# A change to a kernel

A Trainium2 kernel in Tile. Each change is traced through the code before it is run; then its result is given, and at the end why.

## The inputs

From the reference program:

~~~python
D_MODEL = 1024
BATCH = 1
SEQ = 256
DEPTH = 2
HEAD_DIM = 64
ROPE_DIM = HEAD_DIM // 4
ROPE_THETA = 500000.0
Q_BLOCK = 128
LN_EPS = 1e-5
DIFF_HEADS = 4
NSA_HEADS = 8
NSA_KV_HEADS = 2
NSA_CMP_LEN = 32
NSA_CMP_STRIDE = 16
NSA_CMP_HIDDEN = 256
NSA_SEL_LEN = 64
NSA_TOPK = 8
NSA_WINDOW = 512
NSA_Q_BLOCK = 64
NSA_N_BRANCH = 3
NSA_BIG = 1e4
NEG = -1e30
FOX_HEADS = D_MODEL // HEAD_DIM
FOX_WIDTH = FOX_HEADS * HEAD_DIM
D_FF = 4 * D_MODEL
ALPHA = (2 * DEPTH) ** 0.25
BETA = (8 * DEPTH) ** -0.25
N_EVEN = (DEPTH + 1) // 2
N_ODD = DEPTH // 2
DIFF_QK = DIFF_HEADS * 2 * HEAD_DIM
DIFF_V = DIFF_HEADS * 2 * HEAD_DIM
NSA_Q = NSA_HEADS * HEAD_DIM
NSA_KV = NSA_KV_HEADS * HEAD_DIM
EVEN_SPLITS = (DIFF_QK, DIFF_QK, DIFF_V, NSA_Q, NSA_KV, NSA_KV, NSA_KV, NSA_KV, NSA_KV, NSA_KV, NSA_HEADS * NSA_N_BRANCH)
EVEN_COLS = sum(EVEN_SPLITS)
EVEN_MIX = DIFF_V + NSA_Q
ODD_SPLITS = (FOX_WIDTH, FOX_WIDTH, FOX_WIDTH, FOX_HEADS)
ODD_COLS = sum(ODD_SPLITS)
DEPTH_2 = 1
def setup_inputs(seed=0):
    out = dict(first_inputs(seed))
    for name, value in second_inputs(seed + 1).items():
        if name != "x":
            out[name + "_2"] = value
    return out
def setup_inputs(seed=0):
    import zlib
    import numpy as np
    out = dict(_drawn_inputs(seed))
    spreads = {}
    factors = {'diff_subln': 3.785,
     'nsa_pe': 3.171,
     'nsa_cmp_b1': 5.353,
     'norm1_g_2': 2.817,
     'attn_sink_2': 64.0}
    for name, (base, spread) in spreads.items():
        noise = np.random.default_rng([zlib.crc32(name.encode()), seed]).standard_normal(out[name].shape)
        drawn = base * np.exp(spread * noise) if base else spread * noise
        out[name] = __import__('jax').numpy.asarray(drawn.astype(out[name].dtype))
    for name, factor in factors.items():
        out[name] = (out[name] * factor).astype(out[name].dtype)
    return out
~~~

## The kernel

This version passes the check below. Parts that the changes do not touch are left out, as marked.

~~~python
import math
from contextlib import ExitStack
import numpy as np
import concourse.bass as bass
import concourse.tile as tile
from concourse import mybir
from concourse._compat import with_exitstack
F32 = mybir.dt.float32
F32R = mybir.dt.float32r
BF16 = mybir.dt.bfloat16
I32 = mybir.dt.int32
AF = mybir.ActivationFunctionType
ALU = mybir.AluOpType
AX = mybir.AxisListType
P = 128
S = 256
D = 1024
ALPHA = 4.0 ** 0.25
NEG = -1e30
NE = 64
def constants():
    c = {}
# ... lines 23 to 33 left out
    col = np.tile(np.arange(64), 4).astype(np.float32)
# ... lines 35 to 47 left out
    U = (np.arange(S)[:, None] <= np.arange(S)[None]).astype(np.float32)
# ... lines 49 to 63 left out
def tile_net(ctx: ExitStack, tc: tile.TileContext, a, out, dbg=None):
    nc = tc.nc
    te, ve, se, ge, sy = nc.tensor, nc.vector, nc.scalar, nc.gpsimd, nc.sync
    x_in = a["x"][0]
    def dump(name, ap):
        if dbg and name in dbg:
            sy.dma_start(dbg[name], ap)
    def bc(ap, *shape):
        return ap.to_broadcast(list(shape))
    cp = ctx.enter_context(tc.tile_pool(name="cp", bufs=1))
    PSUM = bass.MemoryType.PSUM
    pmm = ctx.enter_context(tc.tile_pool(name="pmm", bufs=2, space=PSUM))
    ptp = ctx.enter_context(tc.tile_pool(name="ptp", bufs=2, space=PSUM))
    sm = ctx.enter_context(tc.tile_pool(name="sm", bufs=4))
    xp = ctx.enter_context(tc.tile_pool(name="xp", bufs=2))
    cur = {}
    def ps(tag):
        pool = {"mm": pmm, "tp": ptp}.get(tag) or cur[tag]
        return pool.tile([P, 512], F32, tag=tag, name="ps_" + tag)
    class psum_phase:
        def __init__(self, **tags):
            self.tags = tags
        def __enter__(self):
            self.es = ExitStack()
            cur.clear()
            for t, n in self.tags.items():
                cur[t] = self.es.enter_context(tc.tile_pool(name="p" + t, bufs=n, space=PSUM))
        def __exit__(self, *e):
            self.es.close()
    ident = cp.tile([P, P], F32, name="ident")
    ge.memset(ident, 0.0)
    ge.affine_select(out=ident, in_=ident, compare_op=ALU.not_equal, fill=1.0, base=0,
                     pattern=[[-1, P]], channel_multiplier=1)
    identb = cp.tile([P, P], BF16, name="identb")
    ve.tensor_copy(identb, ident)
    eps5 = cp.tile([P, 2], F32, name="eps5")
    ve.memset(eps5[:, 0:1], 1e-5)
    ve.memset(eps5[:, 1:2], 1e-6)
    x = xp.tile([P, 2, D], F32, tag="x", name="x0")
    for tb in range(2):
        sy.dma_start(x[:, tb], x_in[tb * P:(tb + 1) * P, :])
    def const(name, shape, src=None):
        t = cp.tile(shape, F32, name="c_" + name)
        sy.dma_start(t, a[name] if src is None else src)
        return t
# ... lines 109 to 113 left out
    maskb = cp.tile([P, 2, P], BF16, name="maskb")
    ve.tensor_copy(maskb, masks)
    dense = ctx.enter_context(ExitStack())
    xtp = dense.enter_context(tc.tile_pool(name="xtp", bufs=1))
    raw = dense.enter_context(tc.tile_pool(name="raw", bufs=5))
    hlp = dense.enter_context(tc.tile_pool(name="hlp", bufs=4))
    def load(src, k, n):
        t = raw.tile([P, k, n], F32, tag="raw", name="raw")
        sy.dma_start(t, src)
        return t
    def split(v, k, n):
        h = hlp.tile([P, k, n], F32R, tag="wh", name="wh")
        l = hlp.tile([P, k, n], F32R, tag="wl", name="wl")
        se.activation(h, v, AF.Copy)
        ve.tensor_tensor(l, v, h.bitcast(F32), op=ALU.subtract)
        return h, l
    def mm3(o, xh, xl, wh, wl, start, stop):
        te.matmul(o, xh, wh, start=start, stop=False, skip_group_check=True)
        te.matmul(o, xl, wh, start=False, stop=False, skip_group_check=True)
        te.matmul(o, xh, wl, start=False, stop=stop, skip_group_check=True)
# ... lines 134 to 146 left out
    def split_T(xx, xh, xl):
        for tb in range(2):
            for q in range(2):
                b = ps("tp")
                for j in range(4):
                    te.transpose(b[:, j * P:(j + 1) * P], xx[:, tb, (4 * q + j) * P:(4 * q + j + 1) * P], ident)
                hv = xh[:, 4 * q:4 * q + 4, tb * P:(tb + 1) * P]
                bv = b.rearrange("p (j t) -> p j t", j=4)
                se.activation(hv, bv, AF.Copy)
                ve.tensor_tensor(xl[:, 4 * q:4 * q + 4, tb * P:(tb + 1) * P], bv, hv.bitcast(F32), op=ALU.subtract)
    def xT_tiles():
        xh = xtp.tile([P, 8, S], F32R, tag="xh", name="xh")
        xl = xtp.tile([P, 8, S], F32R, tag="xl", name="xl")
        return xh, xl
    lns = ctx.enter_context(ExitStack())
    lnp = lns.enter_context(tc.tile_pool(name="lnp", bufs=1))
    def load_ln(layer, i):
        g = lnp.tile([P, D], F32, tag="lng", name="lng")
        b = lnp.tile([P, D], F32, tag="lnb", name="lnb")
        sy.dma_start(g, bc(a["ln_gain"][layer, i:i + 1, :], P, D))
        sy.dma_start(b, bc(a["ln_bias"][layer, i:i + 1, :], P, D))
        return g, b
    def ln(acc, xx, gb):
        g, b = gb
        y = xp.tile([P, 2, D], F32, tag="x", name="xn")
        for tb in range(2):
            st = sm.tile([P, 2, 6], F32, tag="st", name="st")
# ... lines 174 to 177 left out
            mv = sm.tile([P, 4], F32, tag="mv", name="mv")
# ... lines 179 to 185 left out
    def mlp(xh, xl, wup, wdn, mp):
        acc = [[ps("acc") for _ in range(2)] for _ in range(2)]
        def up(c):
# ... lines 189 to 202 left out
            hh = mp.tile([P, 4, S], F32R, tag="hh", name="hh")
            hl = mp.tile([P, 4, S], F32R, tag="hl", name="hl")
            for i in range(2):
                rr = mp.tile([P, 512], F32, tag="rr", name="rr")
                sq = mp.tile([P, 512], F32, tag="sq", name="sq")
# ... lines 208 to 212 left out
            return hh, hl
        def down(c, hh, hl):
            for r in range(2):
                r0 = c * 512 + r * 256
                t = load(wdn[r0:r0 + 256, :].rearrange("(k p) f -> p k f", p=P), 2, D)
                for k in range(2):
                    fb = 2 * r + k
                    wh, wl = split(t[:, k, :].rearrange("p (a b) -> p a b", a=2), 2, 512)
                    for tb in range(2):
                        s = slice(tb * P, tb * P + P)
                        for hf in range(2):
                            mm3(acc[tb][hf], hh[:, fb, s], hl[:, fb, s], wh[:, hf, :], wl[:, hf, :],
                                c == 0 and fb == 0, c == 7 and fb == 3)
# ... lines 226 to 232 left out
        return acc
    def out_part(mh, ml, w, hf, r, pt, first, last):
        t = load(w[r * 512:(r + 1) * 512, hf * 512:(hf + 1) * 512].rearrange("(k p) f -> p k f", p=P), 4, 512)
        for h2 in range(2):
            wh, wl = split(t[:, 2 * h2:2 * h2 + 2, :], 2, 512)
            for k in range(2):
                kt = 4 * r + 2 * h2 + k
                for tb in range(2):
                    s = slice(tb * P, tb * P + P)
                    mm3(pt[tb], mh[:, kt, s], ml[:, kt, s], wh[:, k, :], wl[:, k, :],
                        first and h2 == 0 and k == 0, last and h2 == 1 and k == 1)
    def rope16(v, H, tb, ap):
        t = ap.tile([P, 8, 16], F32, tag="ropet", name="ropet")
        r = rope[:, tb]
        ge.tensor_tensor(t[:, :H, 0:8], v[:, :, 8:16], bc(r[:, None, 16:24], P, H, 8), op=ALU.mult)
        ge.tensor_tensor(t[:, :H, 8:16], v[:, :, 0:8], bc(r[:, None, 24:32], P, H, 8), op=ALU.mult)
        ge.tensor_tensor(v[:, :, 0:16], v[:, :, 0:16], bc(r[:, None, 0:16], P, H, 16), op=ALU.mult)
        ge.tensor_tensor(v[:, :, 0:16], v[:, :, 0:16], t[:, :H, :], op=ALU.add)
    def to_T(dst, src, n, tb, eng):
        b = ps("tp")
        for j in range(n):
            te.transpose(b[:, j * P:(j + 1) * P], src[:, j * P:(j + 1) * P], ident)
        bv = b[:, :n * P].rearrange("p (j t) -> p j t", j=n)
        o = dst[:, :, tb * P:(tb + 1) * P]
        if eng is se:
            se.copy(o, bv)
        else:
            ve.tensor_copy(o, bv)
    def scores(q, k0, k1, ap, extra=None):
        pt = ap.tile([P, 2, 384], F32, tag="pt", name="pt")
        l = sm.tile([P, 2, 2], F32, tag="l", name="l")
        m = sm.tile([P, 2, 4], F32, tag="m", name="m")
# ... lines 265 to 281 left out
    def p_T(pv, ap, eng):
        b = ps("tp")
        for j in range(3):
            te.transpose(b[:, j * P:(j + 1) * P], pv[:, j * P:(j + 1) * P], ident)
        t = ap.tile([P, 384], F32, tag="pT", name="pT")
        if eng is se:
            se.copy(t, b[:, :384])
        else:
            ve.tensor_copy(t, b[:, :384])
        return t
    def hl_evac(b, mh, ml):
        se.activation(mh, b, AF.Copy)
        ve.tensor_tensor(ml, b, mh.bitcast(F32), op=ALU.subtract)
    def pv_pair(b, pts, v, start):
        for tb in range(2):
            for h in range(2):
                o = b[h * 64:h * 64 + 64, tb * P:S]
                te.matmul(o, v(h, tb), pts[h][:, tb * S:tb * S + S - tb * P], start=start and tb == 0, stop=False,
                          skip_group_check=True)
    xh, xl = xT_tiles()
    split_T(x, xh, xl)
    W = a["w_in_even"][0]
    def mix_tiles(mixp):
        return (mixp.tile([P, 8, S], F32R, tag="mh", name="mh"), mixp.tile([P, 8, S], F32R, tag="ml", name="ml"))
    with ExitStack() as es:
        mh, ml = mix_tiles(es.enter_context(tc.tile_pool(name="mix0", bufs=1)))
        ap = es.enter_context(tc.tile_pool(name="at0", bufs=2))
        a1 = es.enter_context(tc.tile_pool(name="at0s", bufs=1))
        gb = load_ln(0, 0)
        pe_sb = a1.tile([32, P], F32, name="pe_sb")
        sy.dma_start(pe_sb, a["nsa_pe"][0].rearrange("j (a b) d -> (j a) (b d)", b=2))
        b1_sb = a1.tile([64, 256], F32, name="b1_sb")
        for j in range(2):
            sy.dma_start(b1_sb[32 * j:32 * j + 32, :], bc(a["nsa_cmp_b1"][0, j:j + 1, :], 32, 256))
        w2_sb = a1.tile([P, 2, 2, 64], F32, name="w2_sb")
        sy.dma_start(w2_sb, a["nsa_cmp_w2"][0].rearrange("j (k p) d -> p j k d", p=P))
        lp = a1.tile([P, 256], F32, name="lp")
        sy.dma_start(lp, bc(a["diff_lambda"][0:1].rearrange("o a b -> o (a b)"), P, 256))
        g08 = a1.tile([P, P], F32, name="g08")
        sy.dma_start(g08, bc(a["diff_subln"][0:1, :], P, P))
        ve.tensor_scalar(g08, g08, 0.8, None, op0=ALU.mult)
        lt = sm.tile([P, 2, 64], F32, tag="lt", name="lt", bufs=1)
        lpv = lp.rearrange("p (a b c) -> p a b c", a=2, b=2)
        ve.tensor_mul(lt, lpv[:, :, 0, :], lpv[:, :, 1, :])
        ls = sm.tile([P, 4], F32, tag="ls", name="ls", bufs=1)
# ... lines 327 to 330 left out
        peT = a1.tile([P, 2, 16], F32, name="peT")
# ... lines 332 to 340 left out
        for br in ("s", "w"):
            kT[br] = a1.tile([P, 2, S], F32, name="kT" + br)
            v_sb[br] = a1.tile([P, 2, P], F32, name="v" + br)
        def kv_branch(br, psrc, tb):
            kd = ap.tile([P, 2, 2, 64], F32, tag="kd", name="kd")
            ve.tensor_copy(kd, bc(psrc[:, 0:128].rearrange("p (g d) -> p g d", g=2)[:, :, None, :], P, 2, 2, 64))
            rope16(kd.rearrange("p g e d -> p (g e) d"), 4, tb, ap)
            se.copy(v_sb[br][:, tb, :], psrc[:, 128:256])
            to_T(kT[br], kd.rearrange("p g e d -> p (g e d)"), 2, tb, ve)
        CT = [a1.tile([P, 16, 2, 16], F32, name=f"CT{j}") for j in range(2)]
        ptc = [ps("s") for _ in range(2)]
        for tb in range(2):
            h = ap.tile([P, 4, 2, 64], F32, tag="hc", name="hc")
# ... lines 354 to 370 left out
        gate = a1.tile([P, 2, 24], F32, name="gate")
        for tb in range(2):
            kv_branch("w", c2[tb][:, 0:256], tb)
            se.activation(gate[:, tb], c2[tb][:, 256:280], AF.Exp, scale=-1.0)
        ve.tensor_scalar(gate, gate, 1.0, None, op0=ALU.add)
        ve.reciprocal(gate, gate)
        gv = gate.rearrange("p t (h b) -> p t h b", b=3)
        def qk_chunk(c0, scale, name):
            pt = proj(xh, xl, W, c0, 512)
            T = a1.tile([P, 4, S], F32, name=name)
            for tb in range(2):
                h = ap.tile([P, 8, 64], F32, tag="hq", name="hq")
                se.activation(h.rearrange("p h d -> p (h d)"), pt[tb], AF.Copy, scale=scale)
                rope16(h, 8, tb, ap)
                to_T(T, h.rearrange("p h d -> p (h d)"), 4, tb, ve)
            return T
# ... lines 387 to 394 left out
        hid = a1.tile([64, 256], F32, name="hid")
# ... lines 396 to 400 left out
        hidT = a1.tile([P, 2, 32], F32, name="hidT")
        hidR = a1.tile([P, 2, 2, 4, 16], F32, name="hidR")
        bv = b[:, :128].rearrange("p (k j m) -> p k j m", k=2, j=2)
# ... lines 404 to 413 left out
        vblk = a1.tile([P, 8, 64], F32, name="vblk")
        ve.tensor_tensor(vblk, bc(b2[:, None, 0:64], P, 8, 64), bc(blk[:, :, None], P, 8, 64), op=ALU.mult)
        kcs = a1.tile([32, 2, 64], F32, name="kcs")
        ve.tensor_copy(kcs, bc(b[:32, None, 0:64], 32, 2, 64))
        kct = a1.tile([32, 2, 16], F32, name="kct")
# ... lines 419 to 424 left out
        kcT = a1.tile([P, 32], F32, name="kcT")
        ve.tensor_copy(kcT, b[:, 0:32])
        pcT = a1.tile([P, S], F32, name="pcT")
        for tb in range(2):
# ... lines 429 to 433 left out
            sc = ap.tile([P, 8, 16], F32, tag="scm", name="scm")
            r = sm.tile([P, 2, 8], F32, tag="scr", name="scr")
# ... lines 436 to 448 left out
        def nsa_pair(p):
# ... lines 450 to 453 left out
            for bi, br in ((1, "s"), (2, "w")):
                pt, l = scores(qnT[:, p], kT[br][:, g], kT[br][:, g], ap)
                f = sm.tile([P, 2, 2], F32, tag="f", name="f")
# ... lines 457 to 465 left out
        def diff_head(h, ob, va):
            pt, l = scores(qaT[:, h], kaT[:, h], kaT[:, h], ap)
            f = sm.tile([P, 2, 2], F32, tag="f", name="f")
# ... lines 469 to 483 left out
        va = a1.tile([P, 2, 512], F32, name="va")
        for tb in range(2):
# ... lines 486 to 493 left out
        acc0 = [ps("mm"), ps("mm")]
        out_part(mh, ml, wo, 0, 1, acc0, True, False)
        for qb in range(2):
            sq = ap.tile([P, 512], F32, tag="osq", name="osq")
            se.activation(sq, ob[qb], AF.Square)
            r = sm.tile([P, 4], F32, tag="orr", name="orr")
# ... lines 500 to 502 left out
            on = ap.tile([P, 512], F32, tag="on", name="on")
# ... lines 504 to 512 left out
        if dbg and "mix0" in dbg:
            mt = a1.tile([P, 8, S], F32, name="mt")
            ve.tensor_add(mt, mh.bitcast(F32), ml.bitcast(F32))
            dump("mix0", mt)
        with psum_phase(acc=2):
            out_part(mh, ml, wo, 0, 0, acc0, False, True)
            acc1 = [ps("acc"), ps("acc")]
# ... lines 520 to 525 left out
    def mlp_layer(layer, x):
        gb = load_ln(layer, 1)
        xh, xl = xT_tiles()
        split_T(x, xh, xl)
        with tc.tile_pool(name="mp", bufs=2) as mp, psum_phase(acc=4):
            acc = mlp(xh, xl, a["mlp_w_up"][layer], a["mlp_w_down"][layer], mp)
            return ln(acc, x, gb)
    x = mlp_layer(0, x)
    dump("x2", x)
    if dbg and "stop2" in dbg:
        return
    bp = ctx.enter_context(tc.tile_pool(name="bp", bufs=1, side="right"))
    identr = bp.tile([P, P], F32R, name="identr")
    ve.tensor_copy(identr, ident)
    kTa = bp.tile([P, 2, 512], F32, name="kTa")
    vall = bp.tile([P, 4, P], F32, name="vall")
    nsink = bp.tile([P, 8], F32, name="nsink")
    sy.dma_start(nsink, bc(a["attn_sink_2"][0:1, :], P, 8))
    ve.tensor_scalar(nsink, nsink, -1.0, None, op0=ALU.mult)
    modrow = [bp.tile([P, 512], F32, name=f"mod{g}") for g in range(3)]
    sT = bp.tile([P, 8, 32], F32, name="sT")
    cs = bp.tile([16, 3, P], F32, name="cs")
# ... lines 548 to 557 left out
    def ada(g, wp):
        bt = wp.tile([P, 512], F32, tag="adab", name="adab")
# ... lines 560 to 564 left out
        for kt in range(8):
            t = wp.tile([P, 2048], F32, tag="adaw", name="adaw", bufs=2)
# ... lines 567 to 570 left out
        ve.tensor_tensor(modrow[g], b, bt, op=ALU.add)
    def mod_bcast(which, src, wp):
        g, i0 = which // 2, (which % 2) * 2
        h = wp.tile([P, 512], F32R, tag="mbh", name="mbh")
        l = wp.tile([P, 512], F32R, tag="mbl", name="mbl")
        se.activation(h, modrow[g], AF.Copy)
        ve.tensor_tensor(l, modrow[g], h.bitcast(F32), op=ALU.subtract)
        out = []
        for i in range(2):
            r = 32 * (i0 + i) + src
            e = bc(identr[:, r:r + 1], P, P)
            b = ps("tp")
            te.matmul(b, e, h, start=True, stop=False)
            te.matmul(b, e, l, start=False, stop=True)
            out.append(b)
        return out
    def mod_affine(isc, ish, src, gname, wp):
        A = wp.tile([P, D], F32, tag=f"A{src}", name="A")
        B = wp.tile([P, D], F32, tag=f"B{src}", name="B")
        sy.dma_start(A, bc(a[gname][0:1, :], P, D))
        for i, b in enumerate(mod_bcast(isc, src, wp)):
            s = slice(i * 512, (i + 1) * 512)
            ve.scalar_tensor_tensor(A[:, s], b, 1.0, A[:, s], op0=ALU.add, op1=ALU.mult)
        for i, b in enumerate(mod_bcast(ish, src, wp)):
            se.copy(B[:, i * 512:(i + 1) * 512], b)
        return A, B
    def rms_mod(xx, A, B, hx, wp):
        for tb in range(2):
            scr = wp.tile([P, D], F32, tag="rscr", name="rscr")
            r = sm.tile([P, 2], F32, tag="rms", name="rms")
            se.activation(scr, xx[:, tb], AF.Square, accum_out=r[:, 0:1])
            se.activation(r[:, 0:1], r[:, 0:1], AF.Sqrt, bias=eps5[:, 1:2], scale=1.0 / D)
            ve.reciprocal(r[:, 1:2], r[:, 0:1])
            ve.scalar_tensor_tensor(hx[:, tb], xx[:, tb], r[:, 1:2], A, op0=ALU.mult, op1=ALU.mult)
            ve.tensor_add(hx[:, tb], hx[:, tb], B)
    Wi = a["w_in_2"][0]
    def kv2(pt, slot, rope_fn, wp):
        for tb in range(2):
            kd = wp.tile([P, 2, 2, 64], F32, tag="kd", name="kd")
            ve.tensor_copy(kd, bc(pt[tb][:, 0:128].rearrange("p (g d) -> p g d", g=2)[:, :, None, :], P, 2, 2, 64))
            if rope_fn:
                rope_fn(kd.rearrange("p g e d -> p (g e) d"), 4, tb)
            se.copy(vall[:, 2 * slot + tb, :], pt[tb][:, 128:256])
            to_T(kTa[:, :, slot * S:(slot + 1) * S], kd.rearrange("p g e d -> p (g e d)"), 2, tb, ve)
    with tc.tile_pool(name="cx", bufs=1) as wp, psum_phase(acc=4):
        ada(0, wp)
        A, B = mod_affine(1, 0, 1, "norm1_g_2", wp)
        cx = wp.tile([P, 2, D], F32, name="cx")
        for tb in range(2):
# ... lines 620 to 626 left out
    W = a["w_in_odd"][0]
    with ExitStack() as es:
        mh, ml = mix_tiles(es.enter_context(tc.tile_pool(name="mix1", bufs=1)))
        ap = es.enter_context(tc.tile_pool(name="at1", bufs=2))
        a1 = es.enter_context(tc.tile_pool(name="at1s", bufs=1))
        gb = load_ln(1, 0)
        wf = a1.tile([P, 8, 16], F32, name="wf")
        sy.dma_start(wf, W[:, 3072:3088].rearrange("(k p) f -> p k f", p=P))
        wfh = a1.tile([P, 8, 16], F32R, name="wfh")
        wfl = a1.tile([P, 8, 16], F32R, name="wfl")
        se.activation(wfh, wf, AF.Copy)
        ve.tensor_tensor(wfl, wf, wfh.bitcast(F32), op=ALU.subtract)
        fb = a1.tile([P, 16], F32, name="fb")
        sy.dma_start(fb, bc(a["fox_f_bias"][0:1, :], P, 16))
        cum = a1.tile([P, 2, S], F32, name="cum")
# ... lines 642 to 650 left out
        z = a1.tile([P, 6, 32], F32, name="z")
# ... lines 652 to 666 left out
        for tb in range(2):
            te.matmul(cq[:16, :S], z[:, 5, tb * 16:tb * 16 + 16], cum[:, tb, :], start=tb == 0, stop=tb == 1)
        zero = a1.tile([P, S], F32, name="zero")
        ge.memset(zero, 0.0)
        CK = a1.tile([P, S], F32R, name="CK")
# ... lines 672 to 674 left out
        E = a1.tile([P, 16], F32R, name="E")
        ve.tensor_tensor(E, ident[:, 0:16], ident[:, 32:48], op=ALU.add)
        va = a1.tile([P, 2, D], F32, name="fva")
        fqT = [a1.tile([P, 4, S], F32, name=f"fq{i}") for i in range(2)]
        fkT = [a1.tile([P, 4, S], F32, name=f"fk{i}") for i in range(2)]
        for half in range(2):
            for T, c0, sc_ in ((fqT, 0, 0.125), (fkT, 1024, 1.0)):
                pt = proj(xh, xl, W, c0 + half * 512, 512)
                for tb in range(2):
                    h = ap.tile([P, 512], F32, tag="hq", name="hq")
# ... lines 685 to 689 left out
            for p4 in range(4):
                p = half * 4 + p4
                def extra(b, h):
                    e = bc(E[:, 2 * p + h:2 * p + h + 1], P, P)
                    te.matmul(b[:, 0:P], e, CK[:, 0:P], start=False, stop=False, skip_group_check=True)
                    te.matmul(b[:, P:384], e, CK, start=False, stop=False, skip_group_check=True)
                pt, l = scores(fqT[half][:, p4], fkT[half][:, p4], fkT[half][:, p4], ap, extra)
                f = sm.tile([P, 2, 2], F32, tag="f", name="f")
# ... lines 698 to 707 left out
        acc0 = [ps("mm"), ps("mm")]
        out_part(mh, ml, wo, 0, 0, acc0, True, False)
        pa.__exit__()
        with psum_phase(acc=2):
            out_part(mh, ml, wo, 0, 1, acc0, False, True)
            acc1 = [ps("acc"), ps("acc")]
# ... lines 714 to 717 left out
    with tc.tile_pool(name="ad", bufs=1) as wp:
# ... lines 719 to 725 left out
    with tc.tile_pool(name="hx", bufs=1) as wp:
        A, B = mod_affine(1, 0, 0, "norm1_g_2", wp)
        hx = wp.tile([P, 2, D], F32, name="hx")
# ... lines 729 to 731 left out
    with ExitStack() as es:
        mh, ml = mix_tiles(es.enter_context(tc.tile_pool(name="mix2", bufs=1)))
        ap = es.enter_context(tc.tile_pool(name="at2", bufs=2))
        a1 = es.enter_context(tc.tile_pool(name="at2s", bufs=1))
        pa = psum_phase(s=3, o=1)
        pa.__enter__()
        ropex = a1.tile([P, 2, 64], F32, name="ropex")
        sy.dma_start(ropex, a["ropex"])
        band = a1.tile([P, 2, 4 * S], F32, name="band")
        sy.dma_start(band, a["band"])
        rcnt = a1.tile([P, 4, S], F32, name="rcnt")
        sy.dma_start(rcnt.rearrange("p g t -> p (g t)"), bc(a["rcnt"], P, 4 * S))
        pw = a1.tile([P, 4, P], F32, name="pw")
        sy.dma_start(pw, a["pool_w_2"][0].rearrange("g c d -> c g d"))
        psc = a1.tile([4, P], F32, name="psc")
        sy.dma_start(psc, a["pool_scale_2"][0].rearrange("(g p) -> g p", p=P))
        psT = a1.tile([P, 4], F32, name="psT")
# ... lines 749 to 751 left out
        def ropex_fn(v, H, tb):
# ... lines 753 to 757 left out
            t = ap.tile([P, 2, 8, 2, 16], F32, tag="rx", name="rx")
# ... lines 759 to 765 left out
        qT = a1.tile([P, 4, S], F32, name="qT")
        pt = proj(xh, xl, Wi, 0, 512)
        for tb in range(2):
            h = ap.tile([P, 8, 64], F32, tag="hq", name="hq")
# ... lines 770 to 772 left out
        for p in range(4):
            g = p // 2
            PT = [ap.tile([P, 4, S], F32, tag=f"PT{h}", name="PT") for h in range(2)]
            for qb in range(2):
                bs = [ps("s"), ps("s")]
                m = sm.tile([P, 2], F32, tag="m2", name="m2")
                l = sm.tile([P, 3, 2], F32, tag="l2", name="l2")
                pt = ap.tile([P, 2, 512], F32, tag="pt", name="pt")
# ... lines 781 to 812 left out
        psb = a1.tile([P, 2, 512], F32, name="psb")
        pt = proj(xh, xl, Wi, 768, 512)
        for tb in range(2):
            se.copy(psb[:, tb], pt[tb])
        for g in range(4):
# ... lines 818 to 820 left out
            d = ap.tile([P, S], F32, tag="pd", name="pd")
# ... lines 822 to 827 left out
        wo = a["w_out_2"][0]
        acc0 = [ps("mm"), ps("mm")]
        out_part(mh, ml, wo, 0, 1, acc0, True, False)
        pa.__exit__()
        with psum_phase(acc=2), tc.tile_pool(name="g1p", bufs=1) as gp:
            out_part(mh, ml, wo, 0, 0, acc0, False, True)
            acc1 = [ps("acc"), ps("acc")]
            out_part(mh, ml, wo, 1, 1, acc1, True, False)
            out_part(mh, ml, wo, 1, 0, acc1, False, True)
            G1 = gp.tile([P, D], F32, name="G1")
            for i, b in enumerate(mod_bcast(2, 0, gp)):
                se.copy(G1[:, i * 512:(i + 1) * 512], b)
            x5 = xp.tile([P, 2, D], F32, tag="x", name="x5")
            for tb in range(2):
                for hf in range(2):
                    s = slice(hf * 512, (hf + 1) * 512)
                    ve.tensor_tensor(x5[:, tb, s], (acc0, acc1)[hf][tb], G1[:, s], op=ALU.mult)
                    ve.tensor_add(x5[:, tb, s], x5[:, tb, s], x[:, tb, s])
        x = x5
    moe = ctx.enter_context(ExitStack())
    mo1 = moe.enter_context(tc.tile_pool(name="mo1", bufs=1, side="right"))
    xgh = mo1.tile([P, 2, 8, P], F32R, name="xgh")
    xgl = mo1.tile([P, 2, 8, P], F32R, name="xgl")
    Rr = mo1.tile([P, 2, S], F32R, name="Rr")
    posm = mo1.tile([P, 2, NE], F32, name="posm")
    cnt = mo1.tile([1, 32], I32, name="cnt")
    iota = mo1.tile([P, 4, NE], F32, name="iota")
    ge.iota(iota, pattern=[[NE, 4], [1, NE]], base=0, channel_multiplier=0, allow_small_or_imprecise_dtypes=True)
    G2 = mo1.tile([P, D], F32, name="G2")
    acc_p = moe.enter_context(tc.tile_pool(name="pacc", bufs=4, space=PSUM))
    acc = [[acc_p.tile([P, 512], F32, tag="acc", name="acc") for _ in range(2)] for _ in range(2)]
    with ExitStack() as es:
        a1 = es.enter_context(tc.tile_pool(name="rt", bufs=1))
        A, B = mod_affine(4, 3, 0, "norm2_g_2", a1)
        for i, b in enumerate(mod_bcast(5, 0, a1)):
            se.copy(G2[:, i * 512:(i + 1) * 512], b)
        hx = a1.tile([P, 2, D], F32, name="hx2")
# ... lines 865 to 868 left out
        for tb in range(2):
# ... lines 870 to 872 left out
        wr = a1.tile([P, 8, NE], F32, name="wr")
        sy.dma_start(wr, a["w_router_2"][0].rearrange("(k p) e -> p k e", p=P))
        rb = a1.tile([P, NE], F32, name="rb")
        sy.dma_start(rb, bc(a["router_bias_2"][0:1, :], P, NE))
        wrh = a1.tile([P, 8, NE], F32R, name="wrh")
        wrl = a1.tile([P, 8, NE], F32R, name="wrl")
        se.activation(wrh, wr, AF.Copy)
        ve.tensor_tensor(wrl, wr, wrh.bitcast(F32), op=ALU.subtract)
# ... lines 881 to 886 left out
        sc = a1.tile([P, 2, NE], F32, name="rsc")
        se.activation(sc, lg[:, 0:128].rearrange("p (t e) -> p t e", t=2), AF.Sigmoid)
        bi = a1.tile([P, 2, NE], F32, name="rbi")
        ve.tensor_tensor(bi, sc, bc(rb[:, None, :], P, 2, NE), op=ALU.add)
        bg = bi.rearrange("p t (g e) -> p (t g) e", e=8)
        m = a1.tile([P, 4, 16], F32, name="rm")
        eq = a1.tile([P, 16, 8], F32, name="req")
# ... lines 894 to 901 left out
        gs = a1.tile([P, 2, 16], F32, name="rgs")
# ... lines 903 to 905 left out
        v8 = a1.tile([P, 2, 8], F32, name="rv8")
        gr = a1.tile([P, 2, 16], F32, name="rgr")
        mask = a1.tile([P, 2, NE], F32, name="rmask")
        for tb in range(2):
# ... lines 910 to 915 left out
        for tb in range(2):
            ve.max(out=v8[:, tb], in_=bi[:, tb])
            ve.match_replace(out=mask[:, tb], in_to_replace=v8[:, tb], in_values=bi[:, tb], imm_value=1e30)
        ve.tensor_scalar(mask, mask, 1e30, None, op0=ALU.is_equal)
        gt = a1.tile([P, 2, NE], F32, name="rgt")
        rs = a1.tile([P, 2], F32, name="rrs")
        ve.tensor_tensor(gt, sc, mask, op=ALU.mult)
        ve.tensor_reduce(rs, gt, axis=AX.X, op=ALU.add)
        ve.reciprocal(rs, rs)
        for tb in range(2):
# ... lines 926 to 929 left out
        mkb = a1.tile([P, 2, NE], BF16, name="mkb")
        ve.tensor_copy(mkb, mask)
        tri = a1.tile([P, P], BF16, name="tri")
        ones = a1.tile([P, P], BF16, name="ones")
        ge.memset(ones, 1.0)
        ge.affine_select(out=tri, in_=ones, compare_op=ALU.is_gt, fill=0.0, base=0, pattern=[[1, P]],
                         channel_multiplier=-1)
# ... lines 937 to 943 left out
        ve.tensor_scalar(posm, posm, 1.0, None, op0=ALU.subtract)
        cf = a1.tile([1, 32], F32, name="cf")
        ve.tensor_reduce(cf, pq[:1, 128:192].rearrange("p (a b) -> p a b", b=2), axis=AX.X, op=ALU.max)
        ve.tensor_copy(cnt, cf)
        ap = es.enter_context(tc.tile_pool(name="shp", bufs=2))
# ... lines 949 to 958 left out
        hsh = a1.tile([P, 2, S], F32R, name="hsh")
        hsl = a1.tile([P, 2, S], F32R, name="hsl")
        for tb in range(2):
            sg = ap.tile([P, S], F32, tag="ssg", name="ssg")
# ... lines 963 to 969 left out
        for k in range(2):
            wh, wl = split(t[:, k, :].rearrange("p (a b) -> p a b", a=2), 2, 512)
            for tb in range(2):
                s = slice(tb * P, tb * P + P)
                for hf in range(2):
                    mm3(acc[tb][hf], hsh[:, k, s], hsl[:, k, s], wh[:, hf, :], wl[:, hf, :], k == 0, False)
    dense.close()
    wes = ctx.enter_context(ExitStack())
    wp = wes.enter_context(tc.tile_pool(name="wp", bufs=4))
    mp = wes.enter_context(tc.tile_pool(name="mop", bufs=2))
    def expert_w(e):
        w = wp.tile([P, 2, 8, S], F32, tag="wgu", name="wgu")
        sy.dma_start(w[:, 0], a["w_gate_2"][0, e].rearrange("(p j) f -> p j f", j=8))
        sy.dma_start(w[:, 1], a["w_up_2"][0, e].rearrange("(p j) f -> p j f", j=8))
        d = wp.tile([P, 2, D], F32, tag="wd", name="wd")
        sy.dma_start(d, a["w_down_2"][0, e].rearrange("(p j) f -> p j f", j=2))
        return w, d
    def select(e0, n, r):
        sel = mp.tile([P, 2, n, NE], F32R, tag=f"sel{n}", name="sel", bufs=n // 2)
        for tb in range(2):
            ve.tensor_tensor(sel[:, tb, :n], bc(iota[:, r, None, :], P, n, NE),
                             bc(posm[:, tb, e0:e0 + n, None], P, n, NE), op=ALU.is_equal)
        return sel
    def gather(sel, n):
        xe = mp.tile([P, 8, n * NE], F32, tag=f"xe{n}", name="xe", bufs=n // 2)
        N = n * NE
        for j2 in range(4):
            b = ps("tp")
            for j in range(2):
                o = b[:, j * S:j * S + N]
                for tb in range(2):
                    rhs = sel[:, tb, :n].rearrange("p e s -> p (e s)")
                    te.matmul(o, xgh[:, tb, 2 * j2 + j, :], rhs, start=tb == 0, stop=False)
                    te.matmul(o, xgl[:, tb, 2 * j2 + j, :], rhs, start=False, stop=tb == 1)
            bv = b.rearrange("p (j n) -> p j n", j=2)[:, :, :N]
            if j2 % 2:
                se.copy(xe[:, 2 * j2:2 * j2 + 2, :N], bv)
            else:
                ve.tensor_copy(xe[:, 2 * j2:2 * j2 + 2, :N], bv)
        return xe
    def pair(e0, sel, xe, q, W):
        b = ps("tp")
        for tb in range(2):
            te.matmul(b[:, tb * S:(tb + 1) * S], sel[:, tb, 2 * q:2 * q + 2].rearrange("p e s -> p (e s)"), Rr[:, tb, :],
                      start=True, stop=True)
        bv = b.rearrange("p (t n) -> p t n", t=2)
        sT_ = mp.tile([P, 2, P], F32R, tag="selT", name="selT")
        se.activation(sT_, bv[:, :, 0:P], AF.Copy)
        gsl = mp.tile([P, 1], F32, tag="gsl", name="gsl")
        for h in range(2):
            hs = slice(64 * h, 64 * h + 64)
            gvw = bv[hs, :, P:S].rearrange("p t (l e) -> p t l e", l=2)[:, :, :, e0 + h]
            ve.tensor_reduce(gsl[hs], gvw, axis=AX.XY, op=ALU.add)
        gu = ps("mm")
        for j in range(8):
            for h in range(2):
                te.matmul(gu[64 * h:64 * h + 64, :], xe[:, j, (2 * q + h) * NE:(2 * q + h + 1) * NE], W[h][0][:, :, j, :],
                          start=j == 0, stop=j == 7, skip_group_check=True)
        sg = mp.tile([P, S], F32, tag="sg", name="sg")
        se.activation(sg, gu[:, 0:S], AF.Silu)
        hh = mp.tile([P, 2, P], F32, tag="hh2", name="hh2")
        ve.tensor_tensor(hh.rearrange("p j q -> p q j"), sg.rearrange("p (q j) -> p q j", j=2),
                         gu[:, S:512].rearrange("p (q j) -> p q j", j=2), op=ALU.mult)
        b = ps("tp")
        for j in range(2):
            te.transpose(b[:, j * P:(j + 1) * P], hh[:, j, :], ident)
        hT = mp.tile([P, 2, P], F32, tag="hT2", name="hT2")
        se.copy(hT, b[:, 0:S].rearrange("p (j n) -> p j n", j=2))
        for hf in range(2):
            y = ps("mm")
            for j in range(2):
                for h in range(2):
                    te.matmul(y[64 * h:64 * h + 64, :], hT[:, j, 64 * h:64 * h + 64],
                              W[h][1][:, j, hf * 512:(hf + 1) * 512], start=j == 0, stop=j == 1, skip_group_check=True)
            yh = mp.tile([P, 512], F32R, tag="yh", name="yh")
            yl = mp.tile([P, 512], F32R, tag="yl", name="yl")
            se.activation(yh, y, AF.Copy, scale=gsl)
            ve.scalar_tensor_tensor(yl, y, gsl, yh.bitcast(F32), op0=ALU.mult, op1=ALU.subtract)
            for tb in range(2):
                te.matmul(acc[tb][hf], sT_[:, tb, :], yh, start=False, stop=False, skip_group_check=True)
                te.matmul(acc[tb][hf], sT_[:, tb, :], yl, start=False, stop=True, skip_group_check=True)
    for quad in range(NE // 4):
        sel = select(4 * quad, 4, 0)
        xe = gather(sel, 4)
        for q in range(2):
            e0 = 4 * quad + 2 * q
            Wt = [expert_w(e0), expert_w(e0 + 1)]
            pair(e0, sel, xe, q, Wt)
            tc.no_sync_barrier()
            nv = nc.values_load(cnt[0:1, e0 // 2:e0 // 2 + 1], min_val=0, max_val=256)
            def more(r):
                if r == 4:
                    return
                with tc.If(nv > 64 * r):
                    s2 = select(e0, 2, r)
                    pair(e0, s2, gather(s2, 2), 0, Wt)
                    more(r + 1)
            more(1)
            tc.no_sync_barrier()
    wes.close()
    fin = moe.enter_context(tc.tile_pool(name="fin", bufs=2))
    fg = fin.tile([P, D], F32, tag="fg", name="fg", bufs=1)
    sy.dma_start(fg, bc(a["final_g_2"][None, :], P, D))
    for tb in range(2):
        y = fin.tile([P, D], F32, tag="fy", name="fy")
        r = sm.tile([P, 2], F32, tag="rms", name="rms")
        for hf in range(2):
            s = slice(hf * 512, (hf + 1) * 512)
            ve.tensor_tensor(y[:, s], acc[tb][hf], G2[:, s], op=ALU.mult)
            ve.tensor_add(y[:, s], y[:, s], x[:, tb, s])
        scr = fin.tile([P, D], F32, tag="fs", name="fs")
        se.activation(scr, y, AF.Square, accum_out=r[:, 0:1])
# ... lines 1082 to 1085 left out
_INS = ['x', 'ln_gain', 'ln_bias', 'mlp_w_up', 'mlp_w_down', 'w_in_even', 'w_out_even', 'diff_lambda', 'diff_subln',
# ... lines 1087 to 1090 left out
_OUTS = [((1, 256, 1024), 'float32')]
def kernel(**inputs):
# ... lines 1093 to 1100 left out
    for name, a in data.items():
        arrays[f"in_{name}_dram"] = a
        args[name] = nc.dram_tensor(f"in_{name}_dram", a.shape, _mybir.dt.from_np(a.dtype), kind="ExternalInput").ap()
    outs = []
    for i, (shape, dtype) in enumerate(_OUTS):
        dt = _mybir.dt.from_np(np.dtype(dtype))
        outs.append(nc.dram_tensor(f"out_{i}_dram", shape, dt, kind="ExternalOutput").ap())
# ... lines 1108 to 1112 left out
~~~

## The check

Each version is built for the chip and then run in the instruction-level simulator with its race detector on. The run must end, and the outputs must be finite and agree with the reference within bounds. A version can fail by a data race, a semaphore race, a deadlock, NaN or inf, wrong values, a read of memory that it has not written, or a refusal by the build. The simulator fills memory that was never written with NaN and refuses most reads of bytes that still belong to an earlier tile. Tile gives a tile its slot at its first write; tiles of one tag take their slots in the order in which the code first writes them, while other ready work may be reordered; a deadlock over slots is found when the kernel is built. The race detector takes semaphore waits and drains, with what follows from them, as order. Queue order serves between TensorE's matmuls and transposes, except in the row-tile case below; on another engine it does not order a compute instruction's write after an earlier compute instruction's read, whatever the distance. It also counts as data races, when nothing orders them, two engines on one PSUM bank and 32-partition quadrant, reads included; two matmuls from different row tiles of one tiling mode into one bank and quadrant; and two Pool instructions in which different Q7 cores both read or both write the same 16 partitions, the cores being counted from each operand's start partition. A wait on an engine's compute instruction covers its earlier compute instructions. Most reads of SBUF or PSUM bytes last written under another tensor's name are refused, padding included.

## Change 1, to the kernel above

~~~diff
--- before.py
+++ after.py
@@ -851,8 +851,8 @@
     Rr = mo1.tile([P, 2, S], F32R, name="Rr")
     posm = mo1.tile([P, 2, NE], F32, name="posm")
     cnt = mo1.tile([1, 32], I32, name="cnt")
-    iota = mo1.tile([P, 4, NE], F32, name="iota")
-    ge.iota(iota, pattern=[[NE, 4], [1, NE]], base=0, channel_multiplier=0, allow_small_or_imprecise_dtypes=True)
+    iota = mo1.tile([P, 5, NE], F32, name="iota")
+    ge.iota(iota, pattern=[[NE, 5], [1, NE]], base=0, channel_multiplier=0, allow_small_or_imprecise_dtypes=True)
     G2 = mo1.tile([P, D], F32, name="G2")
     acc_p = moe.enter_context(tc.tile_pool(name="pacc", bufs=4, space=PSUM))
     acc = [[acc_p.tile([P, 512], F32, tag="acc", name="acc") for _ in range(2)] for _ in range(2)]
@@ -984,38 +984,44 @@
         d = wp.tile([P, 2, D], F32, tag="wd", name="wd")
         sy.dma_start(d, a["w_down_2"][0, e].rearrange("(p j) f -> p j f", j=2))
         return w, d
-    def select(e0, n, r):
-        sel = mp.tile([P, 2, n, NE], F32R, tag=f"sel{n}", name="sel", bufs=n // 2)
-        for tb in range(2):
-            ve.tensor_tensor(sel[:, tb, :n], bc(iota[:, r, None, :], P, n, NE),
-                             bc(posm[:, tb, e0:e0 + n, None], P, n, NE), op=ALU.is_equal)
+    def select(e0):
+        sel = mp.tile([P, 2, 4, NE], F32R, tag="sel", name="sel")
+        for tb in range(2):
+            ve.tensor_tensor(sel[:, tb], bc(iota[:, 0, None, :], P, 4, NE),
+                             bc(posm[:, tb, e0:e0 + 4, None], P, 4, NE), op=ALU.is_equal)
         return sel
-    def gather(sel, n):
-        xe = mp.tile([P, 8, n * NE], F32, tag=f"xe{n}", name="xe", bufs=n // 2)
-        N = n * NE
+    def select2(e0, r):
+        sel = mp.tile([P, 2, 4, NE], F32R, tag="selo", name="selo", bufs=1)
+        for tb in range(2):
+            for i in range(2):
+                ve.tensor_tensor(sel[:, tb, 2 * i:2 * i + 2], bc(iota[:, r + i, None, :], P, 2, NE),
+                                 bc(posm[:, tb, e0:e0 + 2, None], P, 2, NE), op=ALU.is_equal)
+        return sel
+    def gather(sel, n, sfx=""):
+        xe = mp.tile([P, 8, n * NE], F32, tag="xe" + sfx, name="xe", bufs=1 if sfx else 2)
         for j2 in range(4):
             b = ps("tp")
             for j in range(2):
-                o = b[:, j * S:j * S + N]
+                o = b[:, j * S:(j + 1) * S]
                 for tb in range(2):
-                    rhs = sel[:, tb, :n].rearrange("p e s -> p (e s)")
+                    rhs = sel[:, tb].rearrange("p e s -> p (e s)")
                     te.matmul(o, xgh[:, tb, 2 * j2 + j, :], rhs, start=tb == 0, stop=False)
                     te.matmul(o, xgl[:, tb, 2 * j2 + j, :], rhs, start=False, stop=tb == 1)
-            bv = b.rearrange("p (j n) -> p j n", j=2)[:, :, :N]
+            bv = b.rearrange("p (j n) -> p j n", j=2)
             if j2 % 2:
-                se.copy(xe[:, 2 * j2:2 * j2 + 2, :N], bv)
+                se.copy(xe[:, 2 * j2:2 * j2 + 2], bv)
             else:
-                ve.tensor_copy(xe[:, 2 * j2:2 * j2 + 2, :N], bv)
+                ve.tensor_copy(xe[:, 2 * j2:2 * j2 + 2], bv)
         return xe
-    def pair(e0, sel, xe, q, W):
+    def stage_a(e0, sel, xe, q, W, sfx=""):
         b = ps("tp")
         for tb in range(2):
             te.matmul(b[:, tb * S:(tb + 1) * S], sel[:, tb, 2 * q:2 * q + 2].rearrange("p e s -> p (e s)"), Rr[:, tb, :],
                       start=True, stop=True)
         bv = b.rearrange("p (t n) -> p t n", t=2)
-        sT_ = mp.tile([P, 2, P], F32R, tag="selT", name="selT")
+        sT_ = mp.tile([P, 2, P], F32R, tag="selT" + sfx, name="selT", bufs=1 if sfx else 2)
         se.activation(sT_, bv[:, :, 0:P], AF.Copy)
-        gsl = mp.tile([P, 1], F32, tag="gsl", name="gsl")
+        gsl = mp.tile([P, 1], F32, tag="gsl" + sfx, name="gsl")
         for h in range(2):
             hs = slice(64 * h, 64 * h + 64)
             gvw = bv[hs, :, P:S].rearrange("p t (l e) -> p t l e", l=2)[:, :, :, e0 + h]
@@ -1025,15 +1031,17 @@
             for h in range(2):
                 te.matmul(gu[64 * h:64 * h + 64, :], xe[:, j, (2 * q + h) * NE:(2 * q + h + 1) * NE], W[h][0][:, :, j, :],
                           start=j == 0, stop=j == 7, skip_group_check=True)
-        sg = mp.tile([P, S], F32, tag="sg", name="sg")
+        sg = mp.tile([P, S], F32, tag="sg", name="sg", bufs=1)
         se.activation(sg, gu[:, 0:S], AF.Silu)
-        hh = mp.tile([P, 2, P], F32, tag="hh2", name="hh2")
+        hh = mp.tile([P, 2, P], F32, tag="hh2" + sfx, name="hh2", bufs=1 if sfx else 2)
         ve.tensor_tensor(hh.rearrange("p j q -> p q j"), sg.rearrange("p (q j) -> p q j", j=2),
                          gu[:, S:512].rearrange("p (q j) -> p q j", j=2), op=ALU.mult)
+        return sT_, gsl, hh
+    def stage_b(sT_, gsl, hh, W, sfx=""):
         b = ps("tp")
         for j in range(2):
             te.transpose(b[:, j * P:(j + 1) * P], hh[:, j, :], ident)
-        hT = mp.tile([P, 2, P], F32, tag="hT2", name="hT2")
+        hT = mp.tile([P, 2, P], F32, tag="hT2", name="hT2", bufs=1)
         se.copy(hT, b[:, 0:S].rearrange("p (j n) -> p j n", j=2))
         for hf in range(2):
             y = ps("mm")
@@ -1048,24 +1056,45 @@
             for tb in range(2):
                 te.matmul(acc[tb][hf], sT_[:, tb, :], yh, start=False, stop=False, skip_group_check=True)
                 te.matmul(acc[tb][hf], sT_[:, tb, :], yl, start=False, stop=True, skip_group_check=True)
-    for quad in range(NE // 4):
-        sel = select(4 * quad, 4, 0)
-        xe = gather(sel, 4)
-        for q in range(2):
-            e0 = 4 * quad + 2 * q
-            Wt = [expert_w(e0), expert_w(e0 + 1)]
-            pair(e0, sel, xe, q, Wt)
-            tc.no_sync_barrier()
-            nv = nc.values_load(cnt[0:1, e0 // 2:e0 // 2 + 1], min_val=0, max_val=256)
-            def more(r):
-                if r == 4:
-                    return
-                with tc.If(nv > 64 * r):
-                    s2 = select(e0, 2, r)
-                    pair(e0, s2, gather(s2, 2), 0, Wt)
-                    more(r + 1)
-            more(1)
-            tc.no_sync_barrier()
+    NP = NE // 2
+    W = {}
+    def load_pair(n):
+        if n < NP:
+            W[n] = [expert_w(2 * n), expert_w(2 * n + 1)]
+    def overflow(n, nv):
+        e0 = 2 * n
+        with tc.If(nv > 64):
+            sel = select2(e0, 1)
+            xe = gather(sel, 4, "o")
+            st = stage_a(e0, sel, xe, 0, W[n], "o")
+            stage_b(*st, W[n], "o")
+            with tc.If(nv > 128):
+                st = stage_a(e0, sel, xe, 1, W[n], "o")
+                stage_b(*st, W[n], "o")
+                with tc.If(nv > 192):
+                    sel = select2(e0, 3)
+                    xe = gather(sel, 4, "o")
+                    st = stage_a(e0, sel, xe, 0, W[n], "o")
+                    stage_b(*st, W[n], "o")
+    load_pair(0)
+    load_pair(1)
+    sels = {0: select(0)}
+    xes = {0: gather(sels[0], 4)}
+    st = stage_a(0, sels[0], xes[0], 0, W[0])
+    for n in range(NP):
+        load_pair(n + 2)
+        stage_b(*st, W[n])
+        if n + 1 < NP:
+            q = (n + 1) // 2
+            st = stage_a(2 * n + 2, sels[q], xes[q], (n + 1) % 2, W[n + 1])
+        if n % 2 == 0 and n + 2 < NP:
+            q = n // 2 + 1
+            sels[q] = select(4 * q)
+            xes[q] = gather(sels[q], 4)
+        tc.no_sync_barrier()
+        nv = nc.values_load(cnt[0:1, n:n + 1], min_val=0, max_val=256)
+        overflow(n, nv)
+        tc.no_sync_barrier()
     wes.close()
     fin = moe.enter_context(tc.tile_pool(name="fin", bufs=2))
     fg = fin.tile([P, D], F32, tag="fg", name="fg", bufs=1)
~~~

### Trace

1. The hunks in order:
   - Hunk 1: `iota` grows from `[P, 4, NE]` to `[P, 5, NE]` (256 B more per partition), and the Pool iota pattern gets 5 rows.
   - Hunk 2a: `select` becomes a fixed four-expert form with tag `sel`. New `select2` uses tag `selo` with one buffer and rows `r`, `r+1`. `gather` always writes 256 columns, under tag `xe` (2 buffers) or `xeo` (1).
   - Hunk 2b: `pair` becomes `stage_a`. The tags `selT`, `gsl` and `hh2` get a suffix form.
   - Hunk 3: `sg` and `hT2` drop to one buffer, `stage_a` returns `sT_, gsl, hh`, and `stage_b` takes them.
   - Hunk 4: the quad loop becomes a software pipeline over `NP = 32` pairs. Weights sit in a dict `W`, loads run two pairs ahead, and `overflow` handles counts above 64.

2. The `iota` values. The pattern `[[NE, 5], [1, NE]]` gives row r the values 64r to 64r+63. Row 4 is 256 to 319. `select2(e0, 3)` reads rows 3 and 4. Does row 4 select a token? `values_load` bounds the count by 256 and positions are counted from zero after `ve.tensor_scalar(posm, posm, 1.0, None, op0=ALU.subtract)`, so none equals 256 or more. Those columns are zeros, are written, and are not used: the last block calls `stage_a` with q=0 only. The tile has 5 rows, so the index is in bounds. Closed.

3. The layout of `select2`. Slots 0 and 1 hold experts e0 and e0+1 at row r. Slots 2 and 3 hold the same experts at row r+1. `stage_a(..., 0, ...)` reads slots 0:2 and `stage_a(..., 1, ...)` reads 2:4. The gate view uses `e0 + h`, with e0 = 2n in both. For count above 64, rows 1 (q=0), 2 (q=1) and 3 (q=0 of the second select) cover 64 to 255. The operand `bc(posm[:, tb, e0:e0 + 2, None], P, 2, NE)` matches the output `[P, 2, NE]`. All operands are in SBUF on VectorE and start at partition 0. Values agree.

4. `gather`. `o = b[:, j * S:(j + 1) * S]` is 256 fp32, two of them in one 2 KiB bank. The group j=0 finishes all four matmuls before j=1 starts with its flag. The Trainium skill's PSUM page says a `first_mm` clears only bits, not data, over the bank and quadrants, so finished j=0 data survives. The evacuation takes all 512 columns, all written. Closed.

5. The main-path indices. The prologue does `stage_a(0, sels[0], xes[0], 0, W[0])`.
   - n=0: `stage_b` of pair 0, then q = 0 and `stage_a(2, sels[0], xes[0], 1, W[1])`. Next `sels[1] = select(4)`.
   - n=1: q = 1, `stage_a(4, sels[1], xes[1], 0, W[2])`.
   - n=15: q = 8, `stage_a(32, sels[8], xes[8], 0, W[16])`. `sels[8]` was made at n=14, by `n // 2 + 1 = 8`.
   - n=31: no next stage.
   
   `load_pair(32)` and `load_pair(33)` do nothing. The indices are right.

6. The slots of `mp` tags. At n=2, `xes[2]` is the third `xe` tile over two slots. It takes the slot of `xes[0]`, last read in `stage_a` for pair 1 at n=0. That is earlier in the code. `selT` for pair n+1 takes the slot of pair n-1, whose `stage_b` ran one trip before. `sg` and `hT2` with one buffer are consumed inside their own stage before the next first write. `selo` in the innermost `If` takes the slot of the first `selo`, whose last read is `stage_a(e0, sel, xe, 1, ...)`, earlier in the code. `xeo` is the same. None of these needs a later instruction to free its slot.

7. Space. The visible per-partition bytes at this point are:
   - `wp` is 4·16384 + 4·8192 = 98304.
   - `mop` is 4096 + 2048 (sel, selo) + 16384 + 8192 (xe, xeo) + 3072 (selT) + about 128 (gsl) + 1024 (sg) + 3072 (hh) + 1024 (hT) + 8192 (yh, yl) = 47232.
   - `xp` is 16384. `mo1` is 8192 + 8192 + 2048 + 512 + 128 + 1280 + 4096 = 24448. The printed tiles of `bp` are 512 + 4096 + 2048 + 32 + 6144 + 1024 + 1536 = 15392.
   
   The sum is 201760, against about 212992 usable by the Trainium skill's SBUF page. `cp` is partly unprinted; the printed tiles of `cp` and `sm` are a few KiB. No overflow is shown, though the total cannot be completed.

8. The weight slots. `wp` has `bufs=4`, so `wgu` and `wd` each have four slots. The old loop loaded two experts per pair, after the barrier that closed the previous pair. The pair before the previous one had been fully used by then, its overflow included.
   The new prologue does `load_pair(0)` and `load_pair(1)`: experts 0, 1, 2, 3 fill all four `wgu` slots and all four `wd` slots.
   At n=0 the first line is `load_pair(2)`. Expert 4 is the fifth `wgu` tile, and its first write is `sy.dma_start(w[:, 0], ...)`. It needs the slot of expert 0.

9. When is expert 0 free? Its readers are `stage_a(0, ..., W[0])` in the prologue, `stage_b(*st, W[0])` at n=0, and then `overflow(0, nv)`. The last calls `stage_a(e0, sel, xe, 0, W[n], "o")` and `stage_b(*st, W[n], "o")` with `W[0]`. A tile's release depends on all its accessors, whether or not the branch is taken at run time. So the slot is freed only after the `If` block of trip 0.

10. Can the waiting load slide past that block? Other ready work may be reordered around a waiting DMA, so `stage_b(0)`, `stage_a` for pair 1, `select(4)` and `gather` can all be scheduled while it waits. Then comes `tc.no_sync_barrier()`, before `values_load` and `overflow(0, nv)`. As a barrier in the scheduled order, it keeps the load of expert 4, written before it, ahead of it. The readers in `overflow(0)` stand behind it.
    The cycle is: load of expert 4 waits on release of expert 0; release waits on the matmuls of `overflow(0)`; these stand behind the barrier; the barrier waits on the load of expert 4. Nothing breaks it, since no fifth slot exists. `wd` has the same cycle.

11. Does a middle trip differ? At n=10, pairs 10 and 11 hold the four slots and `load_pair(12)` needs pair 10, which `overflow(10)` still reads after the barrier. It is the same shape. Only n=30 and n=31, which load nothing, are free of it. The first trip already blocks.

12. The remaining places. `W = {}` rebinds the name formerly holding an input projection. The printed callers of `proj(xh, xl, W, ...)` run before that point, and `stage_a` and `stage_b` take their own `W`. `gu` and `y` keep the 64-partition column split over K=128 from row 0, so no new pair of row tiles arises. `st` stays live across the `If`, in its own unsuffixed slots, apart from the shared `hT2`, `yh` and `yl`, which are consumed within each `stage_b`.

13. Weighing. The arithmetic and indices hold, and the space is tight but not shown to be over. The slot cycle of steps 8 to 10 does not depend on data or timing: five tiles are wanted from four slots before the first can be released. It is met when the kernel is built. The remaining doubt is whether the scheduling barrier lets a DMA pass; the forecast is a slot deadlock on `wgu` at trip 0.

Verdict before the run: it deadlocks (chance of passing: 8 in 100).

### Result

The version deadlocked.

~~~text
DeadlockException: Deadlock detected!
Tile wgu_7881 (needed by I-7882, InstDMACopy from kernel.py::982) is waiting for a slot of tag 'wgu' (without tag= or offset=, a tile's tag is its name) of pool 'wp' (bufs=4); all of that tag's slots are held by wgu_7788, wgu_7793, wgu_7798, wgu_7803.
Tile wd_7884 (needed by I-7885, InstDMACopy from kernel.py::985) is waiting for a slot of tag 'wd' (without tag= or offset=, a tile's tag is its name) of pool 'wp' (bufs=4); all of that tag's slots are held by wd_7791, wd_7796, wd_7801, wd_7806.
If the tiles on a line above must be live at the same time, raise bufs= for their tag or give some of them another tag.
  line 1137, in kernel: with _tile.TileContext(nc) as tc:
~~~

## Trying a fix

Steps 8 to 10 found it: wgu_7881 and wd_7884 are expert 4's tiles, and the four named holders of each tag are experts 0 to 3. The loads belong after the barrier that follows overflow(n, nv); more buffers would cost space that step 7 shows as scarce.

~~~diff
--- before.py
+++ after.py
@@ -1083,5 +1083,4 @@
     st = stage_a(0, sels[0], xes[0], 0, W[0])
     for n in range(NP):
-        load_pair(n + 2)
         stage_b(*st, W[n])
         if n + 1 < NP:
@@ -1096,4 +1095,5 @@
         overflow(n, nv)
         tc.no_sync_barrier()
+        load_pair(n + 2)
     wes.close()
     fin = moe.enter_context(tc.tile_pool(name="fin", bufs=2))
~~~

Pair n is fully read before load_pair(n + 2) asks for its slots, so four per tag suffice, and stage_a still finds W[n + 1] from the previous trip. The trips keep their pipeline. One risk was hidden: the first selo and xeo tiles are read in the second If and their single slots are wanted in the third. If their release waits for the whole block, that deadlocks. The space total is also incomplete. Chance of passing: 72 in 100.

The patched version deadlocked.

~~~text
DeadlockException: Deadlock detected!
Tile selo_8169 (needed by I-8168, BassTileConditionalBlock from kernel.py::1074) is waiting for a slot of tag 'selo' (without tag= or offset=, a tile's tag is its name) of pool 'mop' (bufs=1); all of that tag's slots are held by selo_8001.
If the tiles on a line above must be live at the same time, raise bufs= for their tag or give some of them another tag.
  line 1137, in kernel: with _tile.TileContext(nc) as tc:
~~~

### A second try, on top of the first

The first try's cause holds: the wgu and wd lines are gone, and a fault they hid shows. Line 1074 counts to tc.If(nv > 192). Its select2(e0, 3) makes selo_8169, while selo_8001 from select2(e0, 1) holds the one slot. That tile belongs to the nv > 64 body but is last read by stage_a inside the nv > 128 block, and a block is scheduled as a unit. Its release therefore likely follows that whole block, which contains the waiting one. Step 6 missed this; xeo has the same nesting. The release must precede the nv > 192 block. As a sibling after the nv > 128 block, with nv > 192 implying nv > 128, it keeps the work and order; second buffers would cost 2048 + 8192 bytes.

~~~diff
--- before.py
+++ after.py
@@ -1072,9 +1072,9 @@
                 st = stage_a(e0, sel, xe, 1, W[n], "o")
                 stage_b(*st, W[n], "o")
-                with tc.If(nv > 192):
-                    sel = select2(e0, 3)
-                    xe = gather(sel, 4, "o")
-                    st = stage_a(e0, sel, xe, 0, W[n], "o")
-                    stage_b(*st, W[n], "o")
+            with tc.If(nv > 192):
+                sel = select2(e0, 3)
+                xe = gather(sel, 4, "o")
+                st = stage_a(e0, sel, xe, 0, W[n], "o")
+                stage_b(*st, W[n], "o")
     load_pair(0)
     load_pair(1)
~~~

The first selo and xeo tiles can be released in the nv > 64 body once the nv > 128 block has ended, before the third block needs their slots. The other suffixed tiles are read in the body that makes them. No buffer is added, so the space total is unchanged, though still incomplete. The new risk is two sibling blocks inside one If, a form not seen in the printed kernel; the slot wait should keep their order. Chance of passing: 82 in 100.

The patched version passed the check.

The run confirms that the patched version builds and passes; it was not run on a chip. Both patches cure their deadlocks, with no buffer added. The load of pair n + 2 now starts only after `overflow(n, nv)`, so its overlap with trip n is given up, while it still precedes `stage_b` of pair n + 1. The sibling form proved workable inside one `If`. The explanation of the late `selo` release remains an inference from the message.

## Why change 1 failed

By Tile's slot allocation, a tile keeps its slot until its last reader, a reader in a conditional block included. Before the change, each pair was loaded only after the barrier that closed the previous pair's overflow, so four slots held at most two live pairs. That `tc.no_sync_barrier()` closed the cycle of the moved load is likely; no message names it.

The second deadlock has its own rule: Tile schedules a block as a unit, so a tile made outside a block and read inside it likely keeps its slot until the block ends. A nested block cannot then take that slot. The original nested `If` blocks also used one-buffer tags, `sel2` and `xe2`, but each body made and read its own tiles, with the last read before the next `If`. The change let the `nv > 128` body read the outer body's `sel` and `xe`.

On a chip. The build stops while the instructions are being ordered, so no program exists and nothing reaches a chip.

The trace in hindsight. Steps 8 to 10 decided the first deadlock, and the message agrees for both `wgu` and `wd`. Step 6 is wrong on the innermost `If`: it judged `selo` and `xeo` by code order and did not ask whether a tile of the outer body is released inside a nested block. The second run refuted it for `selo`; `xeo` has the same shape, but no message names it. Step 1 puts the suffix form of `hh2` in hunk 2b, while that line stands in hunk 3, which changes nothing in the forecast. Step 10's claim about the barrier rested on a reading of the builder, as step 13 admitted, and no run tested it alone. Step 7 left the space total open; the patched version fits, since it built and passed.

To carry over. When loads are moved ahead in a software pipeline, count the tiles of the tag that are live at each load, including readers in a conditional block later in the same trip. A count that exceeds `bufs`, the new tile included, makes the load wait for the last reader of one of the tiles that hold the slots. It deadlocks where none of their last readers can be scheduled before the load, for instance because a barrier stands between them. Then move the load behind such a reader, or raise `bufs` where the space allows it. With nested conditional blocks, check also that no inner block wants the slot of an outer tile that is still read inside an enclosing block; make the blocks siblings where the conditions allow it, or give the inner tile a slot of its own.
